# Modulated short-convolution block and gated MLP with nested seven-product Strassen-Winograd matmuls

A Trainium2 kernel in Tile, and a series of changes to it. Each change is traced through the code, then its result is given.

The kernel runs seven phases (`in0`, `out0`, `in1`, `out1`, `gu0`, `gu1`, `down0`) as one list of product slots, and forms each phase's matrix products from seven block products `P1` to `P7`. Most operands are split into a high and a low float32r part on ScalarE and VectorE, multiplied on TensorE, and staged in tagged tiles: 17 `big`, 16 `raw`, 7 `wp`, 2 `rb`. Side work is placed on the slot clock with `schedule`, `later` and generators driven by `run`; it forms block sums of the weights and of the activations and keeps them in DRAM scratch. Each instruction goes through `tc.keep_in_program_order`, and Tile orders a read behind a write only if the write was emitted earlier. The slot arithmetic therefore decides both whether scratch is written before it is read and whether a tag's slots are free in time.

## The inputs

The reference program's inputs, by name, type and shape:

~~~text
x: float32 [1, 2048, 1024]
c: float32 [1, 1024]
ada_w: float32 [1, 1024, 6144]
ada_b: float32 [1, 6144]
norm_gains: float32 [1, 4, 1024]
conv_w_in: float32 [1, 1024, 3072]
conv_w: float32 [1, 3, 1024]
conv_w_out: float32 [1, 1024, 1024]
attn_w_qkv: float32 [0, 1024, 3072]
attn_rel_bias: float32 [0, 16, 513]
attn_w_out: float32 [0, 1024, 1024]
ffn_w_gate_up: float32 [1, 1024, 5632]
ffn_w_down: float32 [1, 2816, 1024]
~~~

## The kernel

This version passes the check below. Parts that the changes do not touch are left out, as marked.

~~~python
from contextlib import ExitStack
from functools import partial
import numpy as np
import concourse.bass as bass
import concourse.tile as tile
from concourse import mybir
from concourse._compat import with_exitstack
F32 = mybir.dt.float32
F32R = mybir.dt.float32r
AF = mybir.ActivationFunctionType
ALU = mybir.AluOpType
P = 128
D = 1024
T = 2048
FF = 2816
KD = D // P
NF = FF // P
FH = NF // 2
EPS = 1e-6
CH = 512
NU = 2
KQ = FH // 2
QW = KQ * 2 * P
PARTS = ((0, 512), (512, 1024), (1024, QW))
LEAD = 3
UNSPLIT = {"P5": "c"}
EARLY = 5
WHOLE, BLOCKS, SUMS, HIGH, LOW = 5, 9, 7, 5, 4
X_LOAD, X_HIGH, X_LOW = 6, 4, 3
GU1_EARLY = 0
INNER_AT = (8, 74, 89, 104, 119, 162, 186)
INNER_EVERY = (9, 5, 5, 5, 5, 8, 8)
NBIG, NWP, NRAW, NTMP, NRB = 17, 7, 16, 10, 2
VB, VG, VW, VC = 0, 48, 80, 104
FEATURES = {"P1": "A11", "P2": "A12", "P3": "S4", "P4": "A22", "P5": "S1", "P6": "S2", "P7": "S3"}
LEAD_TURN = ("P1", "P2", "P7", "P6", "P5", "P3", "P4")
STEP_TURN = ("P1", "P2", "P6", "P5", "P3", "P7", "P4")
INNER_TURN = ("P1", "P7", "P6", "P4", "P5", "P2", "P3")
EARLY_TURN = ("P1", "P2", "P6", "P7", "P5", "P4", "P3")
FIRST_OF = {"P1": "11", "P7": "22", "P6": "21", "P3": "12"}
SECOND_OF = {"P2": "11", "P5": "22", "P4": "21"}
LAST_OF = {"P2": "11", "P5": "22", "P4": "21", "P3": "12"}
PLAIN = {"P2": 0, "P3": 0, "P7": 1, "P4": 1}
RAW_BLOCK = {"P1": 0, "P2": 3, "P3": 2}
@with_exitstack
# ... lines 46 to 61 left out
):
    nc = tc.nc
    class Engine:
        def __init__(self, engine):
            self.engine = engine
        def __getattr__(self, op):
            f = getattr(self.engine, op)
            def emit(*args, **kwargs):
                return tc.keep_in_program_order(f(*args, **kwargs))
            return emit
    V, A, PE, G, SP = map(Engine, (nc.vector, nc.scalar, nc.tensor, nc.gpsimd, nc.sync))
    const = ctx.enter_context(tc.tile_pool(name="const", bufs=1))
    bigs, pairs, raws, sb = (ctx.enter_context(tc.tile_pool(name=n, bufs=1)) for n in ("bigs", "pairs", "raws", "sb"))
    dram = ctx.enter_context(tc.tile_pool(name="dram", bufs=1, space=bass.MemoryType.DRAM))
    ps = ctx.enter_context(tc.tile_pool(name="ps", bufs=1, space=bass.MemoryType.PSUM))
    def big(name, dt=F32):
        return bigs.tile([P, 4, CH], dt, tag="big", bufs=NBIG, name=name)
    def raw(name):
        return raws.tile([P, CH], F32, tag="raw", bufs=NRAW, name=name)
    def pair(name):
        return pairs.tile([P, 2, CH], F32, tag="wp", bufs=NWP, name=name)
    def tmp(name):
        return sb.tile([P, CH + 2], F32, tag="tmp", bufs=NTMP, name=name)
    def small(n, name):
        return sb.tile([P, n], F32, tag="small", bufs=16, name=name)
    def bank(name):
        return ps.tile([P, CH], F32, tag="mm", bufs=8, name=name)
    now = [0]
    waiting = []
    def later(slots, f):
        waiting.append((now[0] + slots, len(waiting), f))
    def run(gen):
        def step():
            n = next(gen, None)
            if n is not None:
                later(n, step)
        step()
    def due():
        while True:
            ready = [w for w in waiting if w[0] <= now[0]]
            if not ready:
                return
# ... lines 104 to 106 left out
    def spare_bank():
        s = slots[min(int(now[0]), len(slots) - 1)]
        return s.ph.kind in ("in", "gu") or s.op not in ("P1", "P2")
    vt = const.tile([P, 112 + 24], F32, name="vt")[:, :112]
    A.dma_start(vt, vec)
    ident = const.tile([P, P], F32, name="ident")
# ... lines 113 to 116 left out
    one = const.tile([P, P], F32, name="one")
    V.memset(one, 1.0)
    mean = const.tile([P, 1], F32, name="mean")
    V.memset(mean, 1.0 / D)
    mhalf = const.tile([P, 4], F32, name="mhalf")
    V.memset(mhalf, -0.5)
    carry = const.tile([P, KD, 2], F32, name="carry")
    V.memset(carry, 0.0)
    cact = const.tile([P, KD], F32, name="cact")
    A.activation(cact, vt[:, VC : VC + KD], AF.Silu)
    mA = [const.tile([P, KD], F32, name=f"mA{i}") for i in range(2)]
    mB = [const.tile([P, KD], F32, name=f"mB{i}") for i in range(2)]
    mG = [const.tile([P, KD], F32, name=f"mG{i}") for i in range(2)]
    def col(t, k):
        return t[:, k : k + 1]
    def columns(row, r, n=4):
        A.copy(r[0:1, : n * P], row[0:1, : n * P])
        for c in range(n):
            PE.transpose(row[:, c : c + 1], r[0:1, c * P : (c + 1) * P], ident[0:1, 0:1])
    def mods_later(ms, pace):
        s2 = {(m, h): sb.tile([P, KD], F32, tag="ms", bufs=4, name=f"ms{m}_{h}") for m in ms for h in range(2)}
        for h in range(2):
            half = slice(h * CH, (h + 1) * CH)
            row = raw(f"c{ms[0]}_{h}")
            SP.dma_start(row, c_row[:, half].to_broadcast((P, CH)))
            todo = [(m, n) for m in ms for n in range(KD)]
            tiles = {}
            def load(i, half=half, todo=todo, tiles=tiles):
                if i < len(todo):
                    m, n = todo[i]
                    tiles[i] = raw(f"ada{m}_{half.start}_{n}")
                    SP.dma_start(tiles[i], ada[m - 1, n][:, half])
            load(0)
            yield pace
            load(1)
            yield pace
            A.activation(row, row, AF.Silu)
            load(2)
            yield pace
            for i, (m, n) in enumerate(todo):
                load(i + 3)
                t = tiles.pop(i)
                V.tensor_tensor_reduce(t, t, row, 1.0, 0.0, ALU.mult, ALU.add, col(s2[m, h], n))
                yield pace
        for m in ms:
            i, which = m // 3, m % 3
            t = small(KD, f"mf{m}")
            V.tensor_tensor(t, s2[m, 0], s2[m, 1], ALU.add)
            b = vt[:, VB + m * KD : VB + (m + 1) * KD]
            if which == 0:
                V.tensor_tensor(mB[i], t, b, ALU.add)
            else:
                V.tensor_tensor(t, t, b, ALU.add)
                g = VG + (2 * i + which - 1) * KD
                if which == 1:
                    V.scalar_tensor_tensor(mA[i], t, 1.0, vt[:, g : g + KD], ALU.add, ALU.mult)
                else:
                    V.tensor_tensor(mG[i], t, vt[:, g : g + KD], ALU.mult)
            yield 1
    def root(v, name):
        q = sb.tile([P, 4], F32, tag="q", bufs=8, name=name + "q")
# ... lines 178 to 186 left out
    def diagonal(q, name):
        dg = tmp(name + "d")
        for t in range(4):
            V.tensor_scalar(dg[:, t * P : (t + 1) * P], ident, q[:, t : t + 1], None, ALU.mult)
        return dg
    def spread(dg, name):
        ps_ = bank(name + "b")
        PE.matmul(ps_, one, dg[:, :CH], start=True, stop=True)
        rb = sb.tile([P, CH], F32, tag="rb", bufs=NRB, name=name + "r")
        A.copy(rb, ps_)
        return rb
    def spread_later(q, name, put, lag=4):
        dg = diagonal(q, name)
        yield lag
        put(spread(dg, name))
    def keep_row(q, name):
        row = scratch([CH], name + "w")
        later(8, lambda: A.dma_start(row.rearrange("(p t) -> p t", t=4), q))
        return row
    def repeat_later(row, name, put):
        rb = sb.tile([P, CH], F32, tag="rb", bufs=NRB, name=name + "r")
        SP.dma_start(rb, row.rearrange("(a n) -> a n", a=1).to_broadcast((P, CH)))
        yield 8
        put(rb)
    def norm_of_sums(acc, name):
        st = bank(name + "s")
        for t in range(4):
            PE.matmul(st[:, t : t + 1], acc[:, t * P : (t + 1) * P], mean, start=True, stop=True)
        v = small(4, name + "v")
        V.tensor_scalar(v, st[:, :4], EPS, None, ALU.add)
        yield 1
        return (yield from root(v, name))
    def norm_of_rows(g, name, put):
        s = [small(4, f"{name}a{i}") for i in range(2)]
        rows = [(t, i) for t in range(4) for i in range(2)]
        xr = {}
        def load(k):
            if k < len(rows):
                t, i = rows[k]
                xr[k] = raw(f"xr{g}{t}{i}")
                r0 = g * CH + t * P
                SP.dma_start(xr[k], x[r0 : r0 + P, i * CH : (i + 1) * CH])
# ... lines 229 to 242 left out
    def scratch(shape, name):
        return dram.tile(shape, F32, name=name)
# ... lines 245 to 252 left out
    def width(kind, grp):
        return CH
# ... lines 255 to 259 left out
    class Blocks:
        NEEDS = {"P1": ("11",), "P2": ("21",), "P7": ("12", "22"), "P6": ("12", "22", "11+")}
        AFTER = {"P5": ("P2", "P6")}
        FROM = {"11": 0, "12": 1, "22": 2, "21": 3, "11+": 0}
        def __init__(self, kind, grp):
            self.kind, self.grp, self.b, self.split, self.summed = kind, grp, {}, {}, set()
        def load(self, op):
            for i in self.NEEDS.get(op, ()):
                if i not in self.b:
                    self.b[i] = load_block(self.kind, self.grp, self.FROM[i])
# ... lines 270 to 279 left out
        def operand(self, op):
            return self.b[{"P1": "11", "P2": "21", "P3": "22", "P4": "21", "P5": "11+", "P6": "11+", "P7": "12"}[op]]
    class Between(Blocks):
        TURN = ("P1", "P3", "P5", "P2", "P7", "P6", "P4")
        NEEDS = {"P1": ("11",), "P3": ("22",), "P5": ("12",), "P2": ("21",)}
        AFTER = {"P5": ("P1",), "P6": ("P5",), "P4": ("P2",)}
# ... lines 286 to 295 left out
        def operand(self, op):
            return self.b[{"P1": "11", "P3": "22", "P5": "11", "P2": "21", "P7": "12", "P6": "11", "P4": "21"}[op]]
    class Single:
        AFTER = {}
        def __init__(self, kind, grp, cols):
            self.kind, self.grp, self.cols = kind, grp, cols
        def load(self, op):
            self.t = raw(f"{self.kind}{self.grp}{op}")[:, : self.cols.stop - self.cols.start]
            if op in ("P1", "P2", "P3"):
                src = weights[self.kind][self.grp, {"P1": 0, "P2": 3, "P3": 2}[op]]
            else:
                src = kept[self.kind, self.grp, op]
            SP.dma_start(self.t, src[:, self.cols])
        def sum(self, op):
            pass
        def operand(self, op):
            return self.t
    def block_sums(pace, E, load, n, store):
        b11, b12 = load(0), load(1)
        yield pace
        b22 = load(2)
        yield pace
        E.tensor_tensor(b11[:, :n], b12[:, :n], b11[:, :n], ALU.subtract)
        later(2, partial(store, "P5", b11))
        b21 = load(3)
        yield pace
        E.tensor_tensor(b12[:, :n], b22[:, :n], b12[:, :n], ALU.subtract)
        later(2, partial(store, "P7", b12))
        yield pace
        E.tensor_tensor(b22[:, :n], b22[:, :n], b11[:, :n], ALU.subtract)
        later(2, partial(store, "P6", b22))
        yield pace
        E.tensor_tensor(b21[:, :n], b21[:, :n], b22[:, :n], ALU.subtract)
        later(2, partial(store, "P4", b21))
        yield pace
    def sums_later(kind, grps, pace):
        for grp in grps:
            for op in ("P5", "P7", "P6", "P4"):
                kept[kind, grp, op] = scratch([P, CH], f"k{kind}{grp}{op}")
            store = lambda op, t, grp=grp: A.dma_start(kept[kind, grp, op], t)
            yield from block_sums(pace, G, partial(load_block, kind, grp), CH, store)
    outer_w = {op: [w_down[b, v] for v in range(4)] + [w_rest[b]] for op, b in RAW_BLOCK.items()}
    inner_w, rest_w = {}, {}
    def from_hbm(src, name):
        t = raw(name)
        SP.dma_start(t[:, : src.shape[-1]], src)
        return t
    def outer_sums(pace, E):
        for op in ("P5", "P7", "P6", "P4"):
            outer_w[op] = [scratch([P, QW], f"kdown{op}{v}") for v in range(4)] + [scratch([P, CH], f"kdown{op}r")]
        for v in range(5):
            for c0, c1 in PARTS if v < 4 else ((0, CH),):
                part = lambda t, c0=c0, c1=c1: t[:, c0:c1]
                src = [w_down[b, v] if v < 4 else w_rest[b] for b in range(4)]
                load = lambda b, src=src, part=part, v=v: from_hbm(part(src[b]), f"down{v}b{b}")
                store = lambda op, t, part=part, v=v, n=c1 - c0: A.dma_start(part(outer_w[op][v]), t[:, :n])
                yield from block_sums(pace, E, load, c1 - c0, store)
    def inner_sums(op, c0, c1, pace, E):
        src = outer_w[op]
        load = lambda v: from_hbm(src[v][:, c0:c1], f"downq{op}{v}")
        store = lambda o, t: A.dma_start(inner_w[op, o][:, c0:c1], t[:, : c1 - c0])
        yield from block_sums(pace, E, load, c1 - c0, store)
    def inner_rest(op, E):
        t = from_hbm(outer_w[op][4], f"downr{op}")
        rest_w[op] = scratch([P, 2 * P], f"rdown{op}")
        yield 2
        E.tensor_tensor(t[:, : 2 * P], t[:, : 2 * P], t[:, 2 * P :], ALU.subtract)
        yield 2
        A.dma_start(rest_w[op], t[:, : 2 * P])
    def all_inner_sums(op, first, every, pace, E):
        for o in ("P5", "P7", "P6", "P4"):
            inner_w[op, o] = scratch([P, QW], f"qdown{op}{o}")
        for n, (c0, c1) in enumerate(PARTS):
            schedule(first + n * every, lambda c0=c0, c1=c1: run(inner_sums(op, c0, c1, pace, E)))
        schedule(first + len(PARTS) * every - 1, lambda: run(inner_rest(op, E)))
    def feature_sums(o, m, pace, lag, E):
        def load(u, k):
            t = raw(f"x{o}{u}{k}")
            SP.dma_start(t, act_d[u][o][:, k, :])
            return t
        def store(i, t):
            A.dma_start(inner_d[o][i][:, m, :], t)
        x21, x22 = load(1, m), load(1, KQ + m)
        yield pace
        x11 = load(0, m)
        yield pace
        E.tensor_tensor(x22, x21, x22, ALU.add)
        later(lag, partial(store, "S1", x22))
        x12 = load(0, KQ + m)
        yield pace
        E.tensor_tensor(x21, x11, x21, ALU.subtract)
        later(lag, partial(store, "S3", x21))
        yield pace
        E.tensor_tensor(x11, x22, x11, ALU.subtract)
        later(lag, partial(store, "S2", x11))
        yield pace
        E.tensor_tensor(x12, x12, x11, ALU.subtract)
        later(lag, partial(store, "S4", x12))
    class Piece:
        AFTER = {}
        def __init__(self, op, i, part):
            self.op, self.i, self.part, self.split = op, i, part, {}
            self.n = 4 * P if part < 2 or i in PLAIN else 2 * P
        def load(self, _):
            op, i = self.op, self.i
            c0, c1 = PARTS[self.part]
            src = outer_w[op][RAW_BLOCK[i]] if i in RAW_BLOCK else inner_w[op, i]
            self.t = raw(f"down{op}{i}")
            SP.dma_start(self.t[:, : c1 - c0], src[:, c0:c1])
            if self.n > c1 - c0:
                rest = rest_w[op] if i == "P4" else outer_w[op][4][:, : 2 * P] if i == "P2" else outer_w[op][4][:, 2 * P :]
                SP.dma_start(self.t[:, c1 - c0 : self.n], rest)
        def sum(self, op):
            pass
        def operand(self, op):
            return self.t[:, : self.n]
    class Weight:
        def __init__(self, kind, grp, op, of, keep=False, ks=None, whole_words=False):
            self.whole_words = whole_words
            self.kind, self.grp, self.op, self.of, self.keep = kind, grp, op, of, keep
            self.key = (kind, grp, op)
            self.n = of.n if kind == "down" else CH
            if ks:
                self.n = len(ks) * P
                self.of = Single(kind, grp, slice(ks[0] * P, (ks[-1] + 1) * P))
            elif of:
                of.split[op] = self
        def whole(self):
            if self.of is None:
                self.w = pair(f"{self.kind}{self.grp}{self.op}k")
                SP.dma_start(self.w[:, :, : self.n], kept[self.key][:, :, : self.n])
        def blocks(self):
            if self.of:
                self.of.load(self.op)
        def sums(self):
            if self.of:
                for op in self.of.AFTER.get(self.op, ()):
                    advance("low", self.of.split[op].place)
                self.of.sum(self.op)
        def high(self):
            if self.of:
                self.t = self.of.operand(self.op)
                if self.whole_words:
                    return
                self.w = pair(f"{self.kind}{self.grp}{self.op}")
                A.copy(self.w[:, 0, : self.n].bitcast(F32R), self.t)
        def low(self):
            if self.of and not self.whole_words:
                w, n = self.w, self.n
                V.tensor_tensor(w[:, 1, :n].bitcast(F32R), self.t, w[:, 0, :n], ALU.subtract)
                if self.keep:
                    kept[self.key] = scratch([P, 2, CH], f"k{self.kind}{self.grp}{self.op}")
                    E, lag = (SP, 1) if self.kind == "gu" else (A, 2)
                    later(lag, lambda: E.dma_start(kept[self.key][:, :, :n], w[:, :, :n]))
    class Phase:
        def __init__(self, kind, u):
            self.kind, self.u, self.name = kind, u, f"{kind}{u}"
            self.A = {}
            if kind == "in":
                turn = ((0,), (1,), (2,), (3,)) if u == 0 else ((1,), (0, 2), (3,))
                self.groups = [(f, j) for js in turn for f in "cCb" for j in js]
            elif kind == "gu":
                self.groups = [("g", f + FH * i) for f in range(FH) for i in range(2)]
            else:
                self.groups = [("z", i) for i in range(4)]
            self.state = [Group(self, n, *g) for n, g in enumerate(self.groups)] if kind != "down" else []
    class Slot:
        def __init__(self, ph, n, op, sub=0):
            self.ph, self.n, self.op, self.sub = ph, n, op, sub
            self.g = ph.state[n]
            self.key, self.ks, subs = 0, range(4), 1
            if ph.kind == "out" and op in ("P1", "P2"):
                self.ks, subs = (range(3), range(3, 4))[sub], 2
            self.first, self.last = sub == 0, sub == subs - 1
            if ph.kind == "in":
                self.grp = 3 * self.g.i + "cCb".index(self.g.what)
            else:
                self.grp = n
    class Step:
        def __init__(self, ph, op, i, part):
            self.ph, self.op, self.i, self.part, self.n = ph, op, i, part, -1
            units = [(k, g) for k in range(KQ) for g in range(2)][4 * part : 4 * part + 4]
            if part == 2 and i in PLAIN:
                units += [(KQ, g) for g in range(2)]
            self.units = units
    def resident(ph):
        early = EARLY if ph.name == "in0" else LEAD
        s = [Slot(ph, n, op) for op in LEAD_TURN for n in range(early if op in ("P1", "P2") else LEAD)]
        for n in range(LEAD, len(ph.groups)):
            if n >= early:
                s += [Slot(ph, n, "P1"), Slot(ph, n, "P2")]
            if n > LEAD:
                s.append(Slot(ph, n - 1, "P3"))
            s += [Slot(ph, n, "P6"), Slot(ph, n, "P7")]
            if n > LEAD:
                s.append(Slot(ph, n - 1, "P4"))
            s.append(Slot(ph, n, "P5"))
        return s + [Slot(ph, n, "P3"), Slot(ph, n, "P4")]
    def lockstep(ph):
        turn = [("P1", 0), ("P2", 0), ("P1", 1), ("P2", 1)] + [(op, 0) for op in STEP_TURN[2:]]
        return [Slot(ph, n, op, sub) for op, sub in turn for n in range(4)]
    def nested(ph):
        return [Step(ph, op, i, part) for op in STEP_TURN
                for i in (EARLY_TURN if op == STEP_TURN[0] else INNER_TURN) for part in range(len(PARTS))]
    class Group:
        def __init__(self, ph, n, what, i):
            self.ph, self.n, self.what, self.i = ph, n, what, i
            self.name = f"{ph.name}{what}{i}"
            self.done = set()
        def dst(self, c):
# ... lines 506 to 520 left out
        def after(self, op):
# ... lines 522 to 539 left out
            if op in ("P5", "P7") and {"P5", "P7"} <= self.done:
                V.tensor_tensor(self.c22, self.pd, self.c22, ALU.add)
                self.ready("22")
        def ready(self, c):
            self.done.add(c)
            getattr(self, "ready_" + self.what)(c)
# ... lines 546 to 558 left out
        def ready_C(self, c):
            self.ready_c(c, 4)
        def taps(self, u, j, pos):
# ... lines 562 to 565 left out
            w = lambda tap: col(vt, VW + tap * KD + j)
            def rest():
                V.scalar_tensor_tensor(t, u[:, 1 : CH + 1], w(1), t, ALU.mult, ALU.add)
                V.scalar_tensor_tensor(t, u[:, 0:CH], w(0), t, ALU.mult, ALU.add)
# ... lines 570 to 614 left out
        def ready_z(self, c):
# ... lines 616 to 623 left out
            if ph.tiles_done[tok] == KD:
                ph.half_ready(tok)
    def add_square(acc, key, z, name, E=G, lag=1, in_turn=True):
        def square(t):
            if in_turn:
# ... lines 629 to 638 left out
    def store_operands(d, k, *os):
        for o, src in os:
            SP.dma_start(d[o][:, k, :], src)
    stay = [{} for _ in range(NU)]
    def sums(t, d, k, name, own=None):
        s1, s2, s4 = (tmp(f"{name}{i}")[:, :CH] for i in (1, 2, 4))
        store = partial(store_operands, d, k)
# ... lines 646 to 666 left out
        store(("S4", s4))
    def high(t, kn, name):
        hi = big(name + "h", F32R)
        A.copy(hi[:, :kn, :], t[:, :kn, :])
        return hi
    def low(t, hi, kn, name=None):
        lo = big(name + "l", F32R) if name else t.bitcast(F32R)
        V.tensor_tensor(lo[:, :kn, :], t[:, :kn, :], hi[:, :kn, :].bitcast(F32), ALU.subtract)
        return hi, lo
    def scaled(t, i, kk, rb, k4):
        V.scalar_tensor_tensor(t[:, k4, :], t[:, k4, :], col(mA[i], kk * 4 + k4), rb, ALU.mult, ALU.mult)
    def shifted(t, i, kk, k4):
        A.activation(t[:, k4, :], t[:, k4, :], AF.Identity, bias=col(mB[i], kk * 4 + k4))
    class Features:
        def __init__(self, ph, src, rb, i):
            self.ph, self.src, self.rb, self.i, self.t, self.hi = ph, src, rb, i, {}, {}
            self.place = {"a": (0, 0), "b": (0, 1), "c": (1, 0), "d": (1, 1)}
        def load(self, *keys):
            for key in keys:
                self.t[key] = big(f"{self.ph.name}{key}")
                self.src(self.t[key], *self.place[key])
        def scale(self, key, k4s=range(4)):
            tok, kk = self.place[key]
            for k4 in k4s:
                scaled(self.t[key], self.i, kk, self.rb[tok], k4)
        def shift(self, key, k4s=range(4)):
            for k4 in k4s:
                shifted(self.t[key], self.i, self.place[key][1], k4)
        def s1(self):
            V.tensor_tensor(self.t["c"], self.t["c"], self.t["d"], ALU.add)
        def s4(self):
            V.tensor_tensor(self.t["b"], self.t["b"], self.t["a"], ALU.subtract)
        SOURCE = {"A11": "a", "A12": "b", "S3": "e", "S2": "a", "S1": "c", "S4": "b", "A22": "d"}
        def high(self, op):
            self.hi[op] = high(self.t[self.SOURCE[op]], 4, self.ph.name + op)
        def low(self, op):
            self.ph.A[op, 0] = low(self.t[self.SOURCE[op]], self.hi[op], 4, self.ph.name + op)
        def upper(self, op, shift=False, less=None):
            t, name = self.t[self.SOURCE[op]], self.ph.name + op
            A_ = self.ph.A[op, 0] = big(name + "h", F32R), big(name + "l", F32R)
            for k4 in range(4):
                if shift:
                    self.shift(self.SOURCE[op], (k4,))
                if less:
                    a, b = (self.t[x] for x in less)
                    V.tensor_tensor(t[:, k4, :], a[:, k4, :], b[:, k4, :], ALU.subtract)
                A.copy(A_[0][:, k4, :], t[:, k4, :])
        def s3(self):
            self.t["e"] = big(f"{self.ph.name}e")
            self.upper("S3", less=("a", "c"))
        def lower(self, op, k4s):
            t, (hi, lo) = self.t[self.SOURCE[op]], self.ph.A[op, 0]
            for k4 in k4s:
                V.tensor_tensor(lo[:, k4, :], t[:, k4, :], hi[:, k4, :].bitcast(F32), ALU.subtract)
    def normalized(f, at, early):
        for op, off, step in (
            ("P1", -12, partial(f.load, "a")), ("P1", -9, partial(f.scale, "a")),
            ("P1", -8, partial(f.upper, "A11", True)), ("P1", -7, partial(f.lower, "A11", (0, 1))),
            ("P1", -6, partial(f.lower, "A11", (2, 3))),
            ("P2", -11, partial(f.load, "b")), ("P2", -9, partial(f.scale, "b", (0, 1))),
            ("P2", -8, partial(f.scale, "b", (2, 3))),
            ("P2", -7, partial(f.upper, "A12", True)), ("P2", -6, partial(f.lower, "A12", (0, 1))),
            ("P2", -5, partial(f.lower, "A12", (2, 3))),
            ("P7", -11, partial(f.load, "c")), ("P7", -8, partial(f.scale, "c")), ("P7", -7, partial(f.shift, "c")),
            ("P7", -6, f.s3), ("P7", -5, partial(f.lower, "S3", (0, 1))), ("P7", -4, partial(f.lower, "S3", (2, 3))),
            ("P6", -12, partial(f.load, "d")), ("P6", -7, partial(f.scale, "d")), ("P6", -6, partial(f.shift, "d")),
            ("P6", -5, f.s1), ("P6", -4, partial(f.upper, "S2", less=("c", "a"))),
            ("P6", -4, partial(f.lower, "S2", (0, 1))), ("P6", -3, partial(f.lower, "S2", (2, 3))),
            ("P5", -6, partial(f.high, "S1")), ("P5", -5, partial(f.low, "S1")),
            ("P3", -8, f.s4), ("P3", -6, partial(f.high, "S4")), ("P3", -5, partial(f.low, "S4")),
            ("P4", -7, partial(f.high, "A22")), ("P4", -6, partial(f.low, "A22")),
        ):
            at(op, off - early, step)
    def loaded(ph, slots, first):
        d = y_d[ph.u]
        tiles = {}
        for n, s in enumerate(slots):
            if s.n == 0:
                op = FEATURES[s.op]
                k0 = 0
                k = slice(s.ks[0], s.ks[-1] + 1)
# ... lines 748 to 750 left out
                def load(op=op, k0=k0, k=k, t=tiles[op, s.key], name=name):
                    if not t:
                        t[0] = big(name)
                    SP.dma_start(t[0][:, k, :], d[op][:, k0 + k.start : k0 + k.stop, :])
                def upper(k=k, t=tiles[op, s.key], name=name):
                    if len(t) < 2:
                        t[1] = big(name + "h", F32R)
                    A.copy(t[1][:, k, :], t[0][:, k, :])
                def lower(op=op, key=s.key, k=k, t=tiles[op, s.key]):
                    lo = t[0].bitcast(F32R)
                    V.tensor_tensor(lo[:, k, :], t[0][:, k, :], t[1][:, k, :].bitcast(F32), ALU.subtract)
                    ph.A[op, key] = t[1], lo
                if op in ("A11", "A12", "S1", "S2"):
                    if s.sub == 0:
# ... lines 765 to 768 left out
                        def upper_of(src, last=last):
                            A.copy(last()[0], src)
                        def lower_of(src, last=last):
                            hi, lo = last()
                            V.tensor_tensor(lo, src, hi.bitcast(F32), ALU.subtract)
# ... lines 774 to 777 left out
                        schedule(first + n - ahead + 3, partial(upper, k))
                        schedule(first + n - ahead + 4, partial(lower, k=k))
                    continue
                schedule(first + n - 6, load)
                schedule(first + n - 4, upper)
                schedule(first + n - 3, lower)
    def streamed(ph, steps, first):
        tiles, of = [], {}
        ph.at = of
        for n, s in enumerate(steps):
            for k, g in s.units:
                if g == 0 and k < KQ:
                    tiles.append((n, s.op, s.i, k))
            if s.units[-1][0] == KQ and (s.op, "rest", PLAIN[s.i]) not in of:
                rest(ph, s.op, PLAIN[s.i], first + n)
        for j in range(0, len(tiles), 4):
            four = tiles[j : j + 4]
            t = {}
            for x, (n, op, i, k) in enumerate(four):
                of[op, i, k] = t, x
            def load(four=four, t=t, j=j):
                t[0] = big(f"down0x{j}")
                x = 0
                while x < len(four):
                    _, op, i, k = four[x]
                    m = sum(four[y][1:3] == (op, i) for y in range(x, len(four)))
                    o = FEATURES[op]
                    if i in ("P1", "P2", "P4"):
                        src = act_d[i == "P4"][o][:, (0 if i == "P1" else KQ) + k :][:, :m, :]
                    else:
                        src = inner_d[o][FEATURES[i]][:, k : k + m, :]
                    SP.dma_start(t[0][:, x : x + m, :], src)
                    x += m
            def upper(t=t, m=len(four), j=j):
                t[1] = big(f"down0x{j}h", F32R)
                A.copy(t[1][:, :m, :], t[0][:, :m, :])
            def lower(t=t, m=len(four)):
                t[2] = t[0].bitcast(F32R)
                V.tensor_tensor(t[2][:, :m, :], t[0][:, :m, :], t[1][:, :m, :].bitcast(F32), ALU.subtract)
            n = four[0][0]
            sums = any(op == "P1" and i in ("P5", "P6", "P7") and k == KQ - 1 for _, op, i, k in four)
            ready = 4 if sums else -X_LOAD
            schedule(first + max(n - X_LOAD, ready), load)
            schedule(first + max(n - X_HIGH, ready + 1), upper)
            schedule(first + max(n - X_LOW, ready + 2), lower)
    def rest(ph, op, u, at):
        t = {}
        ph.at[op, "rest", u] = t, 0
        def load():
            if (op, "rest") not in ph.parts:
                ph.parts[op, "rest"] = big(f"down0r{op}")
            t[0] = ph.parts[op, "rest"][:, u : u + 1, :]
            SP.dma_start(t[0], act_d[u][FEATURES[op]][:, FH - 1 :, :])
        def upper():
            t[1] = ph.parts[op, "rest"][:, 2 + u : 3 + u, :].bitcast(F32R)
            A.copy(t[1], t[0])
        def lower():
            t[2] = t[0].bitcast(F32R)
            V.tensor_tensor(t[2], t[0], t[1].bitcast(F32), ALU.subtract)
        schedule(at - 6, load)
        schedule(at - 4, upper)
        schedule(at - 3, lower)
    phases = [Phase(k, u) for k, u in (("in", 0), ("out", 0), ("in", 1), ("out", 1),
                                       ("gu", 0), ("gu", 1), ("down", 0))]
    slots, first, own = [], {}, {}
    for ph in phases:
        ph.last = ph is phases[-1]
        own[ph.name] = s = {"out": lockstep, "down": nested}.get(ph.kind, resident)(ph)
        ph.y, ph.parts, ph.acc, ph.tiles_done = {}, {}, {}, [0, 0]
        if slots and slots[-1].ph.kind in ("in", "gu") and not ph.last:
            first[ph.name] = len(slots) - 2
            slots[-2:] = s[:2] + slots[-2:] + s[2:]
        else:
            first[ph.name] = len(slots)
            slots += s
    events = {}
    def schedule(slot, f):
        events.setdefault(max(slot, 0), []).append(f)
    order, of = [], {}
# ... lines 857 to 888 left out
    BEFORE = {"low": "high", "high": "sums", "sums": "blocks"}
# ... lines 890 to 896 left out
    def supply(i):
        for step, (_, ahead) in steps.items():
            advance(step, position[i + ahead])
    rb1 = {}
    def put(d, key, rb):
        d[key] = rb
    def after_out(ph, tok):
# ... lines 904 to 912 left out
        def load(k):
            z, xt = raw(f"zz{u}{tok}{k}"), raw(f"xx{u}{tok}{k}")
            SP.dma_start(z, z_d[u][tok][:, k, :])
            SP.dma_start(xt, xt_d[u * 2 + tok, k // 4][:, (k % 4) * CH : (k % 4 + 1) * CH])
            tiles[k] = z, xt
# ... lines 918 to 933 left out
    def after_down(ph, u, tok):
# ... lines 935 to 939 left out
        yield 1.5 if tok else 4
        q = yield from norm_of_sums(ph.acc[u, tok], f"o{u}{tok}")
        if tok:
            yield from spread_later(q, f"o{u}{tok}", partial(put, rb, 0), 1)
        else:
            row = keep_row(q, f"o{u}{tok}")
            yield 9 + 6 * u
            yield from repeat_later(row, f"o{u}{tok}", partial(put, rb, 0))
        tiles = {}
        def load(k):
            tiles[k] = raw(f"xo{u}{tok}{k}")
            SP.dma_start(tiles[k], x1_d[u][tok][:, k, :])
        load(0)
        load(1)
        yield 2
        for k in range(KD):
            if k + 2 < KD:
                load(k + 2)
            z, xt = ph.z(u, tok, k), tiles.pop(k)
            V.scalar_tensor_tensor(z, z, col(mG[1], k), rb[0], ALU.mult, ALU.mult)
            V.tensor_tensor(xt, xt, z, ALU.add)
            later(0.5 if tok else 1, partial(A.dma_start, out_tile(u, tok, k), xt))
            yield 0.5 if tok else 1.5
    LAST = (0, 1)
    def out_tile(u, tok, k):
        return out[u * 2 + tok, k // 4][:, (k % 4) * CH : (k % 4 + 1) * CH]
    ON_PE, ON_POOL, LAST_TURN = (4, 5, 6, 7), (1, 2), (0, 4, 1, 5, 6, 2, 7, 3)
    def sums_of_squares(ph, sq, first):
        for t in range(4):
            PE.matmul(col(ph.st, t + 4 * first), sq[:, t * P : (t + 1) * P], mean, start=True, stop=True)
    def all_but_one(ph):
        ph.st = bank("lasts")
        sums_of_squares(ph, ph.acc[LAST], True)
    def last_half(ph):
        u, tok = LAST
        sums = {}
        def add_x(k):
            sums[k] = bank(f"lastx{k}")
            PE.matmul(sums[k], ident, ph.xt[k], start=True, stop=False, skip_group_check=True)
# ... lines 979 to 1011 left out
    def inner_products(ph):
        ph.tiles_done = {(u, tok): 0 for u in range(NU) for tok in range(2)}
        ph.sum, ph.bank, parts = {}, {}, {}
        def tile_of(name, u, n):
            if (name, u) not in ph.sum:
                ph.sum[name, u] = big(f"down0z{name}{u}")
            return ph.sum[name, u][:, n, :]
        def z(u, tok, k):
            return tile_of({(0, 0): "C11", (0, 1): "C12", (1, 0): "U", (1, 1): "C22"}[tok, k // 4], u, k % 4)
# ... lines 1021 to 1037 left out
        def evict(op, i, g):
# ... lines 1039 to 1061 left out
            if LAST_OF.get(i) == c and op in ("P2", "P3", "P7", "P4"):
                tok, up = {"P2": (0, 0), "P3": (0, 1), "P7": (1, 1), "P4": (1, 0)}[op]
                done(u, tok, n + 4 * up)
        def product(s, only=None):
            op, i = s.op, s.i
            kind = {"P2": "pb", "P7": "pd", "P4": "pd"}.get(i, "pa")
# ... lines 1068 to 1096 left out
        def tile_ready(tok, n, zt, ph=ph):
            later(1, partial(SP.dma_start, z_d[ph.u][tok][:, n, :], zt))
        def half_ready(tok, ph=ph):
            run(after_out(ph, tok))
        ph.z, ph.tile_ready, ph.half_ready = z, tile_ready, half_ready
    def from_xt(u):
        return lambda t, tok, kk: SP.dma_start(t, xt_d[u * 2 + tok, kk].rearrange("p (a b) -> p a b", a=4))
    def start():
# ... lines 1105 to 1107 left out
        s2 = [sb.tile([P, KD], F32, tag="ms", bufs=4, name=f"ms1_{h}") for h in range(2)]
# ... lines 1109 to 1115 left out
        def load_scale(q):
            t = mods[1, q] = big(f"ada1_{q}")
            for i in range(2):
                SP.dma_start(pair_of(t, i), two(ada[0, 2 * q + i]))
# ... lines 1120 to 1124 left out
        def squares(tok, rs):
            if tok not in sq:
                sq[tok] = small(4, f"a{tok}")
            for r in rs:
                t = pair_of(xr[tok][r // 2], r % 2)
                A.activation(t, t, AF.Square, scale=1.0 / 32.0, accum_out=col(sq[tok], r))
        def factor(tok, meanwhile=lambda: None):
            v = small(4, f"v{tok}")
            V.tensor_scalar(v, sq[tok], EPS, None, ALU.add)
# ... lines 1134 to 1142 left out
        def turned(q):
            columns(rows[q], mods[0, q][:, 0, :], 2)
# ... lines 1145 to 1148 left out
        def fold(q):
# ... lines 1150 to 1154 left out
            V.tensor_tensor(mB[0][:, n], rows[q][:, :2], vt[:, VB + n.start : VB + n.stop], ALU.add)
        def mult(key, k4):
            t = f.t[key][:, k4, :]
            V.tensor_tensor(t, t, rb[f.place[key][0]], ALU.mult)
        def shift(key, k4):
            t, k = f.t[key][:, k4, :], f.place[key][1] * 4 + k4
            A.activation(t, t, AF.Identity, bias=col(mB[0], k), scale=col(mA[0], k))
        def upper(op, k4):
            if (op, 0) not in ph.A:
                ph.A[op, 0] = big(f"{ph.name}{op}h", F32R), big(f"{ph.name}{op}l", F32R)
            A.copy(ph.A[op, 0][0][:, k4, :], f.t[f.SOURCE[op]][:, k4, :])
        def lower(op, k4):
            hi, lo = ph.A[op, 0]
            V.tensor_tensor(lo[:, k4, :], f.t[f.SOURCE[op]][:, k4, :], hi[:, k4, :].bitcast(F32), ALU.subtract)
# ... lines 1169 to 1172 left out
        def follow(first, ns=range(3)):
            for n in ns:
                slots[first + n].g.after(slots[first + n].op)
        def passed(i):
            now[0] = i
            due()
# ... lines 1179 to 1206 left out
        def warm(n):
            for _ in range(n):
                PE.matmul(b, one, w, start=True, stop=True)
# ... lines 1210 to 1303 left out
        def e(k):
            V.tensor_tensor(f.t["e"][:, k, :], f.t["a"][:, k, :], f.t["c"][:, k, :], ALU.subtract)
            upper("S3", k)
# ... lines 1307 to 1349 left out
    for ph in phases[1:]:
# ... lines 1351 to 1355 left out
        for i, s in enumerate(slots):
            if s.ph is ph and s.n == 0 and s.op not in turn:
                turn[s.op] = i
        def at(op, off, fn, turn=turn):
            schedule(turn[op] + off, fn)
        if ph.kind == "in":
            rb_in = {}
            for tok in range(2):
                g = ph.u * 2 + tok
                schedule(f - 69 + 26 * tok, lambda g=g, tok=tok: run(norm_of_rows(g, f"r{g}", partial(put, rb_in, tok))))
            normalized(Features(ph, from_xt(ph.u), rb_in, 0), at, 0)
        else:
            rb = {}
            src = lambda t, tok, kk, u=ph.u: SP.dma_start(t, x1_d[u][tok][:, kk * 4 : kk * 4 + 4, :])
            for tok, op in ((0, "P1"), (1, "P7")):
                go = lambda u=ph.u, tok=tok, rb=rb: run(repeat_later(rb1[u, tok], f"h{u}{tok}", partial(put, rb, tok)))
                at(op, -18 - 2 * ph.u, go)
            normalized(Features(ph, src, rb, 1), at, GU1_EARLY * ph.u)
    schedule(24, lambda: run(sums_later("out", range(4), 2)))
    gu0, gu1, down = (first[n] for n in ("gu0", "gu1", "down0"))
    schedule(gu0 + 4, lambda: run(outer_sums(0.95, V)))
    for n, op in enumerate(STEP_TURN):
        all_inner_sums(op, gu0 + INNER_AT[n], INNER_EVERY[n], 1.25, V)
    for m in range(KQ):
        for n, op in enumerate(STEP_TURN):
            at = (28 * (m + 1) + 10 + 4 * n, 1.0, 3) if m < KQ - 1 else (149 + 10 * n, 1.0, 3) if n else (149, 0.7, 1.5)
            schedule(gu1 + at[0], lambda op=op, m=m, at=at: run(feature_sums(FEATURES[op], m, *at[1:], V)))
    schedule(first["out0"] - 2, lambda: run(mods_later((3,), 1.25)))
    schedule(first["out0"] - 23, lambda: run(mods_later((2,), 1.0)))
    schedule(first["in1"] + 60, lambda: run(mods_later((4,), 1.25)))
    schedule(gu1 + 4, lambda: run(mods_later((5,), 1.25)))
    schedule(len(slots) - 2, lambda: before_last(phases[-1]))
    def multiply(s, ks=None, follow=True):
        g, op = s.g, s.op
        ks = ks or s.ks
# ... lines 1391 to 1435 left out
def kernel(x, c, ada_w, ada_b, norm_gains, conv_w_in, conv_w, conv_w_out,
# ... lines 1437 to 1450 left out
    QUADS = ((0, 0), (0, 1), (1, 1), (1, 0))
# ... lines 1452 to 1478 left out
    args = [nc.dram_tensor(n, a.shape, F32, kind="ExternalInput").ap() for n, a in arrays.items()]
    args.append(nc.dram_tensor("out_d", (T // CH, 2, P, 4 * CH), F32, kind="ExternalOutput").ap())
# ... lines 1481 to 1486 left out
~~~

## The check

Each version is built for the chip and then run in the instruction-level simulator with its race detector on. The run must end, and the outputs must be finite and agree with the reference within bounds. A version can fail by a data race (a PSUM bank conflict among them), a semaphore race, a deadlock, NaN or inf, wrong values, a read of memory that it has not written, or a refusal by the build. The simulator fills memory that was never written with NaN and refuses most reads of bytes that still belong to an earlier tile. Tile gives a tile its slot at its first write; tiles of one tag take their slots in the order in which the code first writes them, while other ready work may be reordered; a deadlock over slots is found when the kernel is built.

## Change 1, to the kernel above

~~~diff
--- before.py
+++ after.py
@@ -701,10 +701,12 @@
             self.hi[op] = high(self.t[self.SOURCE[op]], 4, self.ph.name + op)
         def low(self, op):
             self.ph.A[op, 0] = low(self.t[self.SOURCE[op]], self.hi[op], 4, self.ph.name + op)
-        def upper(self, op, shift=False, less=None):
+        def upper(self, op, shift=False, less=None, k4s=range(4)):
             t, name = self.t[self.SOURCE[op]], self.ph.name + op
-            A_ = self.ph.A[op, 0] = big(name + "h", F32R), big(name + "l", F32R)
-            for k4 in range(4):
+            if k4s[0] == 0:
+                self.ph.A[op, 0] = big(name + "h", F32R), big(name + "l", F32R)
+            A_ = self.ph.A[op, 0]
+            for k4 in k4s:
                 if shift:
                     self.shift(self.SOURCE[op], (k4,))
                 if less:
@@ -721,8 +723,8 @@
     def normalized(f, at, early):
         for op, off, step in (
             ("P1", -12, partial(f.load, "a")), ("P1", -9, partial(f.scale, "a")),
-            ("P1", -8, partial(f.upper, "A11", True)), ("P1", -7, partial(f.lower, "A11", (0, 1))),
-            ("P1", -6, partial(f.lower, "A11", (2, 3))),
+            ("P1", -7, partial(f.upper, "A11", True, k4s=(0, 1))), ("P1", -6, partial(f.lower, "A11", (0, 1))),
+            ("P1", -6, partial(f.upper, "A11", True, k4s=(2, 3))), ("P1", -5, partial(f.lower, "A11", (2, 3))),
             ("P2", -11, partial(f.load, "b")), ("P2", -9, partial(f.scale, "b", (0, 1))),
             ("P2", -8, partial(f.scale, "b", (2, 3))),
             ("P2", -7, partial(f.upper, "A12", True)), ("P2", -6, partial(f.lower, "A12", (0, 1))),
~~~

The change lets `upper` work on a subset of `k4s` and splits the `A11` step into halves, the first moved from offset -8 to -7 and the second placed at -6. Two things are to be checked: whether each `lower` of `A11` is emitted after the `upper` that fills its columns and before its products, and whether the `big` tiles, now first written in another order, still get slots.

`upper` runs for `A11` with `k4s=(0, 1)` at -7 and `k4s=(2, 3)` at -6; other calls keep `range(4)`. `k4s[0] == 0` holds for the first call and for the default, so both tiles are made at -7 and the second call takes `self.ph.A[op, 0]`. `lower` of (0, 1) stands at -6 and of (2, 3) at -5, each one slot after its columns were copied. The first `P1` product is at 0, five slots on. `s3`, the next reader of `a`, runs at `P7` -6, slot 0 or later. Every column is shifted and copied before its reader.

`b` is loaded at `P2` -11, which is -8 where `P2` starts three slots after `P1`, so there it is now first written ahead of the `A11` high tile. At -8 the phase holds `a` and `b` instead of three tiles; at -7 it holds three instead of four; from -6 on the sets are equal. No tile's last reader moves, and `b` and the high tile at most trade places, so the first write in each place of the order, among the 17 `big` slots, meets no more live tiles than before.

Verdict: it passes the check.

Result: the version passed the check.

## Change 2, to the kernel above

This one passes the check and is taken as given; a later change starts from it.

~~~diff
--- before.py
+++ after.py
@@ -28,8 +28,7 @@
 WHOLE, BLOCKS, SUMS, HIGH, LOW = 5, 9, 7, 5, 4
 X_LOAD, X_HIGH, X_LOW = 6, 4, 3
 GU1_EARLY = 0
-INNER_AT = (8, 74, 89, 104, 119, 162, 186)
-INNER_EVERY = (9, 5, 5, 5, 5, 8, 8)
+INNER_AT, INNER_EVERY = (20, 40, 150, 170, 60, 190, 210), 6
 NBIG, NWP, NRAW, NTMP, NRB = 17, 7, 16, 10, 2
 VB, VG, VW, VC = 0, 48, 80, 104
 FEATURES = {"P1": "A11", "P2": "A12", "P3": "S4", "P4": "A22", "P5": "S1", "P6": "S2", "P7": "S3"}
@@ -368,7 +367,7 @@
         for n, (c0, c1) in enumerate(PARTS):
             schedule(first + n * every, lambda c0=c0, c1=c1: run(inner_sums(op, c0, c1, pace, E)))
         schedule(first + len(PARTS) * every - 1, lambda: run(inner_rest(op, E)))
-    def feature_sums(o, m, pace, lag, E):
+    def feature_sums(o, m, pace, E):
         def load(u, k):
             t = raw(f"x{o}{u}{k}")
             SP.dma_start(t, act_d[u][o][:, k, :])
@@ -380,17 +379,17 @@
         x11 = load(0, m)
         yield pace
         E.tensor_tensor(x22, x21, x22, ALU.add)
-        later(lag, partial(store, "S1", x22))
+        later(3, partial(store, "S1", x22))
         x12 = load(0, KQ + m)
         yield pace
         E.tensor_tensor(x21, x11, x21, ALU.subtract)
-        later(lag, partial(store, "S3", x21))
+        later(3, partial(store, "S3", x21))
         yield pace
         E.tensor_tensor(x11, x22, x11, ALU.subtract)
-        later(lag, partial(store, "S2", x11))
+        later(3, partial(store, "S2", x11))
         yield pace
         E.tensor_tensor(x12, x12, x11, ALU.subtract)
-        later(lag, partial(store, "S4", x12))
+        later(3, partial(store, "S4", x12))
     class Piece:
         AFTER = {}
         def __init__(self, op, i, part):
@@ -1373,13 +1372,12 @@
             normalized(Features(ph, src, rb, 1), at, GU1_EARLY * ph.u)
     schedule(24, lambda: run(sums_later("out", range(4), 2)))
     gu0, gu1, down = (first[n] for n in ("gu0", "gu1", "down0"))
-    schedule(gu0 + 4, lambda: run(outer_sums(0.95, V)))
+    schedule(gu0 + 64, lambda: run(outer_sums(1.0, G)))
     for n, op in enumerate(STEP_TURN):
-        all_inner_sums(op, gu0 + INNER_AT[n], INNER_EVERY[n], 1.25, V)
+        all_inner_sums(op, gu0 + INNER_AT[n], INNER_EVERY, 1.5, V)
     for m in range(KQ):
         for n, op in enumerate(STEP_TURN):
-            at = (28 * (m + 1) + 10 + 4 * n, 1.0, 3) if m < KQ - 1 else (149 + 10 * n, 1.0, 3) if n else (149, 0.7, 1.5)
-            schedule(gu1 + at[0], lambda op=op, m=m, at=at: run(feature_sums(FEATURES[op], m, *at[1:], V)))
+            schedule(gu1 + 28 * (m + 1) + 10 + 4 * n, lambda op=op, m=m: run(feature_sums(FEATURES[op], m, 1.0, V)))
     schedule(first["out0"] - 2, lambda: run(mods_later((3,), 1.25)))
     schedule(first["out0"] - 23, lambda: run(mods_later((2,), 1.0)))
     schedule(first["in1"] + 60, lambda: run(mods_later((4,), 1.25)))
~~~

## Change 3, on top of change 2

This one passes the check and is taken as given; some later changes start from it.

~~~diff
--- before.py
+++ after.py
@@ -315,17 +315,17 @@
         b22 = load(2)
         yield pace
         E.tensor_tensor(b11[:, :n], b12[:, :n], b11[:, :n], ALU.subtract)
-        later(2, partial(store, "P5", b11))
+        later(3, partial(store, "P5", b11))
         b21 = load(3)
         yield pace
         E.tensor_tensor(b12[:, :n], b22[:, :n], b12[:, :n], ALU.subtract)
-        later(2, partial(store, "P7", b12))
+        later(3, partial(store, "P7", b12))
         yield pace
         E.tensor_tensor(b22[:, :n], b22[:, :n], b11[:, :n], ALU.subtract)
-        later(2, partial(store, "P6", b22))
+        later(3, partial(store, "P6", b22))
         yield pace
         E.tensor_tensor(b21[:, :n], b21[:, :n], b22[:, :n], ALU.subtract)
-        later(2, partial(store, "P4", b21))
+        later(3, partial(store, "P4", b21))
         yield pace
     def sums_later(kind, grps, pace):
         for grp in grps:
@@ -357,9 +357,9 @@
     def inner_rest(op, E):
         t = from_hbm(outer_w[op][4], f"downr{op}")
         rest_w[op] = scratch([P, 2 * P], f"rdown{op}")
-        yield 2
+        yield 3
         E.tensor_tensor(t[:, : 2 * P], t[:, : 2 * P], t[:, 2 * P :], ALU.subtract)
-        yield 2
+        yield 3
         A.dma_start(rest_w[op], t[:, : 2 * P])
     def all_inner_sums(op, first, every, pace, E):
         for o in ("P5", "P7", "P6", "P4"):
~~~

## Change 4, to the kernel above

~~~diff
--- before.py
+++ after.py
@@ -28,8 +28,8 @@
 WHOLE, BLOCKS, SUMS, HIGH, LOW = 5, 9, 7, 5, 4
 X_LOAD, X_HIGH, X_LOW = 6, 4, 3
 GU1_EARLY = 0
-INNER_AT = (8, 74, 89, 104, 119, 162, 186)
-INNER_EVERY = (9, 5, 5, 5, 5, 8, 8)
+INNER_AT = (74, 90, 106, 122, 172, 338, 362)
+INNER_EVERY = (5, 5, 5, 5, 10, 8, 8)
 NBIG, NWP, NRAW, NTMP, NRB = 17, 7, 16, 10, 2
 VB, VG, VW, VC = 0, 48, 80, 104
 FEATURES = {"P1": "A11", "P2": "A12", "P3": "S4", "P4": "A22", "P5": "S1", "P6": "S2", "P7": "S3"}
~~~

The change gives the inner sums of all seven outer products later start slots and two of them new spacings, with those of `P7` and `P4` at `gu0 + 338` and `gu0 + 362`. Two things are to be checked: whether `inner_w` and `rest_w` for `P7` and `P4` are stored before `Piece.load` reads them, and whether the `raw` slots suffice where these sums meet the tiles of the `down` phase.

`gu0` has 154 slots and `gu1` follows two early, so `down` begins at `gu0 + 308`. The `P7` sums start at 338, 346 and 354 and `inner_rest` at 361. Five steps of 1.25, at most two slots each, and a store lag of 2 end them by 366. `P7` is sixth in `STEP_TURN`: its first step is 105, slot 413, and `BLOCKS = 9` puts its first `Piece.load` at 404. The `P4` sums start at 362, 370 and 378, end by 390, and the first `P4` piece, step 126, loads at 425. Both are stored in time.

In `down` a piece is loaded nine steps ahead and last read by `low` four ahead: six `raw` tiles. Feature runs start ten slots apart and last eight: four tiles. Inner runs eight slots apart, with the `inner_rest` tile, hold at most five. That is 15 of 16. The `xo` tiles of `after_down` do not meet them, since `tok` 0 also needs the `P3` product, steps 84 to 104, and the sums end by step 82.

Verdict: it passes the check.

Result: the version passed the check.

## Change 5, on top of change 3

~~~diff
--- before.py
+++ after.py
@@ -1377,7 +1377,7 @@
         all_inner_sums(op, gu0 + INNER_AT[n], INNER_EVERY, 1.5, V)
     for m in range(KQ):
         for n, op in enumerate(STEP_TURN):
-            schedule(gu1 + 28 * (m + 1) + 10 + 4 * n, lambda op=op, m=m: run(feature_sums(FEATURES[op], m, 1.0, V)))
+            schedule(gu1 + 28 * (m + 1) + 14 + 4 * n, lambda op=op, m=m: run(feature_sums(FEATURES[op], m, 1.0, V)))
     schedule(first["out0"] - 2, lambda: run(mods_later((3,), 1.25)))
     schedule(first["out0"] - 23, lambda: run(mods_later((2,), 1.0)))
     schedule(first["in1"] + 60, lambda: run(mods_later((4,), 1.25)))
~~~

The change starts every `feature_sums` run four slots later, at an offset of 14 instead of 10. Two things are to be checked: whether the `inner_d` entries of `A11` for `m = KQ - 1` are stored before the `load` in `streamed` reads them, and whether the `raw` tiles of the shifted runs still find free slots at the start of the `down` phase.

`down` begins at `gu1 + 156`: the 154 slots of `gu1` and two of `gu0` among its first. For `m = 4`, `n = 0` the `A11` run now starts at 28 * 5 + 14 = `gu1 + 154`. At pace 1.0 `x11` is formed at 158, and `later(3, partial(store, "S2", x11))` emits the store of column 4 at `gu1 + 161`.

In `streamed` the four beginning at step 7 is `P6` with k = 2, 3, 4 and `P7` with k = 0. `sums` is true for it, so it loads at `first + max(7 - 6, 4)`, `gu1 + 160`. Its first DMA reads `inner_d["A11"]["S2"]` for columns 2 to 4 at once. Columns 2 and 3 come from earlier runs. Column 4 is stored one slot after the load is emitted, so nothing orders the load behind it.

The runs keep their spacing of four slots and their lifetimes, seven `raw` tiles at most, beside six pieces: 13 of 16. Slots are not the trouble; the load brings in a column not yet written.

Verdict: it produces NaN or inf.

Result: the version produced NaN or inf.

~~~text
NonfiniteError: fA11S2_136 has 65536 nan elements, 33.33333333333333%
~~~

## Change 6, on top of change 3

~~~diff
--- before.py
+++ after.py
@@ -28,7 +28,8 @@
 WHOLE, BLOCKS, SUMS, HIGH, LOW = 5, 9, 7, 5, 4
 X_LOAD, X_HIGH, X_LOW = 6, 4, 3
 GU1_EARLY = 0
-INNER_AT, INNER_EVERY = (20, 40, 150, 170, 60, 190, 210), 6
+INNER_AT = (74, 90, 106, 122, 172, 338, 362)
+INNER_EVERY = (5, 5, 5, 5, 10, 8, 8)
 NBIG, NWP, NRAW, NTMP, NRB = 17, 7, 16, 10, 2
 VB, VG, VW, VC = 0, 48, 80, 104
 FEATURES = {"P1": "A11", "P2": "A12", "P3": "S4", "P4": "A22", "P5": "S1", "P6": "S2", "P7": "S3"}
@@ -1372,12 +1373,12 @@
             normalized(Features(ph, src, rb, 1), at, GU1_EARLY * ph.u)
     schedule(24, lambda: run(sums_later("out", range(4), 2)))
     gu0, gu1, down = (first[n] for n in ("gu0", "gu1", "down0"))
-    schedule(gu0 + 64, lambda: run(outer_sums(1.0, G)))
+    schedule(gu0 + 4, lambda: run(outer_sums(1.1, V)))
     for n, op in enumerate(STEP_TURN):
-        all_inner_sums(op, gu0 + INNER_AT[n], INNER_EVERY, 1.5, V)
+        all_inner_sums(op, gu0 + INNER_AT[n], INNER_EVERY[n], 1.5, V)
     for m in range(KQ):
         for n, op in enumerate(STEP_TURN):
-            schedule(gu1 + 28 * (m + 1) + 10 + 4 * n, lambda op=op, m=m: run(feature_sums(FEATURES[op], m, 1.0, V)))
+            schedule(gu1 + 28 * (m + 1) + 10 + (4 if m < KQ - 1 else 10) * n, lambda op=op, m=m: run(feature_sums(FEATURES[op], m, 1.0, V)))
     schedule(first["out0"] - 2, lambda: run(mods_later((3,), 1.25)))
     schedule(first["out0"] - 23, lambda: run(mods_later((2,), 1.0)))
     schedule(first["in1"] + 60, lambda: run(mods_later((4,), 1.25)))
~~~

The change gives the inner sums new starts and spacings, moves `outer_sums` to `V` at `gu0 + 4` with pace 1.1, and spaces the last `feature_sums` by 10 slots. Two things are to be checked: whether `inner_d`, `inner_w` and `rest_w` are stored before `streamed` and `Piece.load` read them, and whether the 16 `raw` slots serve the sums that now overlap the `down` phase.

For `m = 4` the `A11` run starts at `gu1 + 150` and stores `S3` and `S2` at 156 and 157; `streamed` loads them at `gu1 + 160`. The `P4` sums and rest are stored by `gu0 + 391`, and the first `P4` piece loads at 425; for `P7` it is 367 against 404. In `down` four feature tiles, six pieces and at most six tiles of sums fit the 16 `raw` slots.

What decides is `outer_w`. `later` counts from `now[0]` and `due` tests `w[0] <= now[0]`, so waits round up to the clock's half slot (`int(now[0])`, `yield 0.5`): 1.1 costs one and a half. The remainder `v = 4` is block 12. It starts at 4 + 72 * 1.5 = `gu0 + 112`, forms `P6` at 118 and stores it at 121.

The `inner_sums` of `P6` reach `load(3)` at 109, 114 and 119, after stores at 94, 103 and 112. But `inner_rest` runs at 106 + 3 * 5 - 1 = 120, and its first line reads `outer_w["P6"][4]`, one slot before that scratch is stored.

Verdict: it produces NaN or inf.

Result: the version produced NaN or inf.

~~~text
NonfiniteError: kdownP6r_6160 has 65536 nan elements, 100%
~~~

## Change 7, on top of change 3

~~~diff
--- before.py
+++ after.py
@@ -35,7 +35,6 @@
 LEAD_TURN = ("P1", "P2", "P7", "P6", "P5", "P3", "P4")
 STEP_TURN = ("P1", "P2", "P6", "P5", "P3", "P7", "P4")
 INNER_TURN = ("P1", "P7", "P6", "P4", "P5", "P2", "P3")
-EARLY_TURN = ("P1", "P2", "P6", "P7", "P5", "P4", "P3")
 FIRST_OF = {"P1": "11", "P7": "22", "P6": "21", "P3": "12"}
 SECOND_OF = {"P2": "11", "P5": "22", "P4": "21"}
 LAST_OF = {"P2": "11", "P5": "22", "P4": "21", "P3": "12"}
@@ -494,8 +493,7 @@
         turn = [("P1", 0), ("P2", 0), ("P1", 1), ("P2", 1)] + [(op, 0) for op in STEP_TURN[2:]]
         return [Slot(ph, n, op, sub) for op, sub in turn for n in range(4)]
     def nested(ph):
-        return [Step(ph, op, i, part) for op in STEP_TURN
-                for i in (EARLY_TURN if op == STEP_TURN[0] else INNER_TURN) for part in range(len(PARTS))]
+        return [Step(ph, op, i, part) for op in STEP_TURN for i in INNER_TURN for part in range(len(PARTS))]
     class Group:
         def __init__(self, ph, n, what, i):
             self.ph, self.n, self.what, self.i = ph, n, what, i
@@ -787,8 +785,8 @@
             for k, g in s.units:
                 if g == 0 and k < KQ:
                     tiles.append((n, s.op, s.i, k))
-            if s.units[-1][0] == KQ and (s.op, "rest", PLAIN[s.i]) not in of:
-                rest(ph, s.op, PLAIN[s.i], first + n)
+            if s.i == INNER_TURN[0] and s.part == 0:
+                rest(ph, s.op, first + n)
         for j in range(0, len(tiles), 4):
             four = tiles[j : j + 4]
             t = {}
@@ -813,29 +811,27 @@
             def lower(t=t, m=len(four)):
                 t[2] = t[0].bitcast(F32R)
                 V.tensor_tensor(t[2][:, :m, :], t[0][:, :m, :], t[1][:, :m, :].bitcast(F32), ALU.subtract)
-            n = four[0][0]
-            sums = any(op == "P1" and i in ("P5", "P6", "P7") and k == KQ - 1 for _, op, i, k in four)
-            ready = 4 if sums else -X_LOAD
-            schedule(first + max(n - X_LOAD, ready), load)
-            schedule(first + max(n - X_HIGH, ready + 1), upper)
-            schedule(first + max(n - X_LOW, ready + 2), lower)
-    def rest(ph, op, u, at):
+            n = first + four[0][0]
+            schedule(n - X_LOAD, load)
+            schedule(n - X_HIGH, upper)
+            schedule(n - X_LOW, lower)
+    def rest(ph, op, at):
         t = {}
-        ph.at[op, "rest", u] = t, 0
+        for u in range(NU):
+            ph.at[op, "rest", u] = t, u
         def load():
-            if (op, "rest") not in ph.parts:
-                ph.parts[op, "rest"] = big(f"down0r{op}")
-            t[0] = ph.parts[op, "rest"][:, u : u + 1, :]
-            SP.dma_start(t[0], act_d[u][FEATURES[op]][:, FH - 1 :, :])
+            t[0] = big(f"down0r{op}")
+            for u in range(NU):
+                SP.dma_start(t[0][:, u, :], act_d[u][FEATURES[op]][:, FH - 1, :])
         def upper():
-            t[1] = ph.parts[op, "rest"][:, 2 + u : 3 + u, :].bitcast(F32R)
-            A.copy(t[1], t[0])
+            t[1] = t[0][:, 2:, :].bitcast(F32R)
+            A.copy(t[1], t[0][:, :2, :])
         def lower():
-            t[2] = t[0].bitcast(F32R)
-            V.tensor_tensor(t[2], t[0], t[1].bitcast(F32), ALU.subtract)
-        schedule(at - 6, load)
-        schedule(at - 4, upper)
-        schedule(at - 3, lower)
+            t[2] = t[0][:, :2, :].bitcast(F32R)
+            V.tensor_tensor(t[2], t[0][:, :2, :], t[0][:, 2:, :], ALU.subtract)
+        schedule(at - 3, load)
+        schedule(at + 1, upper)
+        schedule(at + 2, lower)
     phases = [Phase(k, u) for k, u in (("in", 0), ("out", 0), ("in", 1), ("out", 1),
                                        ("gu", 0), ("gu", 1), ("down", 0))]
     slots, first, own = [], {}, {}
@@ -942,7 +938,7 @@
             yield from spread_later(q, f"o{u}{tok}", partial(put, rb, 0), 1)
         else:
             row = keep_row(q, f"o{u}{tok}")
-            yield 9 + 6 * u
+            yield 18 + 16 * u
             yield from repeat_later(row, f"o{u}{tok}", partial(put, rb, 0))
         tiles = {}
         def load(k):
@@ -958,7 +954,7 @@
             V.scalar_tensor_tensor(z, z, col(mG[1], k), rb[0], ALU.mult, ALU.mult)
             V.tensor_tensor(xt, xt, z, ALU.add)
             later(0.5 if tok else 1, partial(A.dma_start, out_tile(u, tok, k), xt))
-            yield 0.5 if tok else 1.5
+            yield 0.5 if tok else 2
     LAST = (0, 1)
     def out_tile(u, tok, k):
         return out[u * 2 + tok, k // 4][:, (k % 4) * CH : (k % 4 + 1) * CH]
@@ -1377,7 +1373,7 @@
         all_inner_sums(op, gu0 + INNER_AT[n], INNER_EVERY, 1.5, V)
     for m in range(KQ):
         for n, op in enumerate(STEP_TURN):
-            schedule(gu1 + 28 * (m + 1) + 10 + 4 * n, lambda op=op, m=m: run(feature_sums(FEATURES[op], m, 1.0, V)))
+            schedule(gu1 + 28 * (m + 1) + 14 + 4 * n, lambda op=op, m=m: run(feature_sums(FEATURES[op], m, 1.0, V)))
     schedule(first["out0"] - 2, lambda: run(mods_later((3,), 1.25)))
     schedule(first["out0"] - 23, lambda: run(mods_later((2,), 1.0)))
     schedule(first["in1"] + 60, lambda: run(mods_later((4,), 1.25)))
~~~

The change drops `EARLY_TURN` and the `ready` bounds in `streamed`, makes `rest` load both halves at once, starts `feature_sums` four slots later and slows `after_down`. Two things are to be checked: whether `inner_d` of `A11` for `m = KQ - 1` is stored before `streamed` loads it, and whether `act_d[1]` at `FH - 1` is stored before the first `rest` load.

The `A11` run for `m = 4` starts at `gu1 + 154` and stores `S3` at down + 4. Without `ready`, the four with `P7` k = 4 begins at step 4 and loads at down - 2, unwritten. The first `rest` load moves to `at - 3`. These unwritten bytes are met only in the simulator; the build comes first.

`rb` has two slots. Let r be the waits of `root`. `u = 0`, `tok = 0` completes at step 104: waits of 4, 1 and 18 put `o00r` at 127 + r, read from 137 + r to 151 + r. `u = 1` completes at 98: waits of 4, 1 and 34 put `o10r` at 137 + r, read from 147 + r. `u = 1`, `tok = 1` completes at 140: waits of 1.5, 1 and 1 put `A.copy(rb, ps_)` for `o11r` at 143.5 + r, with both slots held.

The first product with `o11r` is on `V` at 145.5 + r. The reads that free a slot, at 151 + r and later, stand behind it in program order, and it waits for the copy. The output stores on `A` stand behind the copy too, so `xo` tiles keep their `raw` slots and the next `xo` load waits as well.

Verdict: it deadlocks.

Result: the version deadlocked.

~~~text
DeadlockException: Deadlock detected!
Tile xo112_16820 (needed by I-16821, InstDMACopy from kernel.py::68) is waiting for a slot of tag 'raw' of pool 'raws' (bufs=16); all of that tag's slots are held by xl0_16762, xl1_16764, xl2_16766, xl3_16768, xl4_16770, xl5_16772, xl6_16774, xl7_16776, xo003_16644, xo004_16691, xo005_16736, xo006_16800, xo100_16795, xo101_16797, xo110_16758, xo111_16760.
Tile o11r_16756 (needed by I-16757, InstTensorCopy from kernel.py::68) is waiting for a slot of tag 'rb' of pool 'sb' (bufs=2); all of that tag's slots are held by o00r_16400, o10r_16603.
If the tiles on a line above must be live at the same time, raise bufs= for their tag or give some of them another tag.
  line 1475, in kernel: with tile.TileContext(nc) as tc:
~~~
